# A change to a kernel

A Trainium2 kernel in raw Bass. Each change is traced through the code before it is run; then its result is given, and at the end why.

## The inputs

From the reference program:

~~~python
D_MODEL = 1024
BATCH = 1
SEQ = 256
DEPTH = 2
CTX_LEN = 256
GRID_W = 64
N_EVEN = (DEPTH + 1) // 2
N_ODD = DEPTH // 2
N_MOD = 9
D_FF = 2816
EPS = 1e-6
DA_HEADS = 4
DA_HD = 64
DA_VD = 2 * DA_HD
ML_HEADS = 4
ML_QK = 64
ML_V = 128
ML_CONV = 3
GLA_HEADS = 4
GLA_K = 128
GLA_V = 256
GLA_RANK = 16
GLA_TAU = 16.0
CHUNK = 64
Q_BLOCK = 128
ROPE_BASE = 10000.0
ROPE_AXIS = DA_HD // 2
EVEN_SPLITS = (DA_HEADS * 2 * DA_HD, DA_HEADS * 2 * DA_HD, DA_HEADS * DA_VD,
               2 * ML_HEADS * ML_QK, ML_HEADS * ML_V, ML_HEADS * ML_V, 4 * ML_HEADS)
EVEN_IN = sum(EVEN_SPLITS)
ODD_SPLITS = (GLA_HEADS * GLA_K, GLA_HEADS * GLA_K, GLA_HEADS * GLA_V, GLA_HEADS * GLA_V, 2 * GLA_RANK)
ODD_IN = sum(ODD_SPLITS)
_first_inputs = first_inputs
_narrow_inputs = first_inputs
N_MIXERS = 3
ROPE_THETA = 10000.0
LN_EPS = 1e-5
RMS_EPS = 1e-6
D_FF_2 = 4 * D_MODEL
MLA_HEADS = 8
MLA_Q_RANK = 512
MLA_KV_RANK = 256
MLA_NOPE = 128
MLA_ROPE = 64
MLA_V = 128
NA_HEADS = 16
def setup_inputs(seed=0):
    out = dict(first_inputs(seed))
    for name, value in second_inputs(seed + 1).items():
        if name != "x":
            out[name + "_2"] = value
    return out
def setup_inputs(seed=0):
    import zlib
    import numpy as np
    out = dict(_drawn_inputs(seed))
    spreads = {}
    factors = {'mlstm_conv_b': 3.464,
     'mlstm_norm_g': 3.177,
     'mla_q_norm_2': 8.0,
     'mla_kv_norm_2': 8.0,
     'na_b_qkv_2': 8.0,
     'na_rpb_2': 8.0}
    for name, (base, spread) in spreads.items():
        noise = np.random.default_rng([zlib.crc32(name.encode()), seed]).standard_normal(out[name].shape)
        drawn = base * np.exp(spread * noise) if base else spread * noise
        out[name] = jnp.asarray(drawn.astype(out[name].dtype))
    for name, factor in factors.items():
        out[name] = (out[name] * factor).astype(out[name].dtype)
    return out
~~~

## The kernel

This version passes the check below. Parts that the changes do not touch are left out, as marked.

~~~python
import math
from contextlib import ExitStack
import numpy as np
import concourse.bass as bass
from concourse import mybir
from concourse.alu_op_type import AluOpType as ALU
F32 = mybir.dt.float32
F32R = mybir.dt.float32r
BF16 = mybir.dt.bfloat16
ACT = mybir.ActivationFunctionType
AX = mybir.AxisListType
P = 128
D = 1024
DT = D // P
NC_TOK = 256
NX_TOK = 256
T = NC_TOK + NX_TOK
TT = T // P
# ... lines 19 to 25 left out
SLOTS, LAG = 7, 2
ADA_SLOTS = 6
HD = 64
# ... lines 29 to 34 left out
GLA_CHUNK = 64
def constant_table():
    parts, at, n = [], {}, 0
    def put(name, a):
# ... lines 39 to 41 left out
        parts.append(full)
# ... lines 43 to 109 left out
def chunks(up, down, sizes):
    n_up, out, at, done = len(up) // len(down), [], 0, 0
    for n in sizes:
        blocks = down[at:at + n].reshape(n, P, DT, P).transpose(2, 0, 1, 3).reshape(n, 8, P, P)
        at += n
        out += [up[done * n_up:(at + AHEAD) * n_up], blocks.transpose(0, 2, 1, 3).reshape(n, P, SLAB)]
        done = at + AHEAD
    return np.concatenate(out)
STREAM = [("ffn00", 66), ("even_mqk", 4), ("even_gates", 1), ("even_mv", 4), ("even_qk", 8), ("even_v", 4),
          ("even_mo", 4), ("even_out", 8), ("ffn01", 66),
          ("ffn10", 66), ("odd_k", 4), ("odd_rank", 1), ("odd_q", 4), ("odd_tm", 8), ("odd_r", 8), ("odd_out", 8), ("ffn11", 66),
          ("mla_down", 7), ("mla_uk0", 1), ("mla_v0", 1), ("mla_pe", 2), ("mla_uq0", 2),
          ("mla_uq2", 2), ("mla_uk1", 1), ("mla_v1", 1), ("mla_out", 8), ("mlp0", 64),
          ("na_k", 8), ("na_q", 5), ("na_v0", 4), ("na_q5", 3), ("na_v1", 4), ("na_out", 8), ("mlp1", 64)]
N_SLABS = sum(n for _, n in STREAM)
AHEAD = 1
SIZES = {"ffn00": (8, 7, 7), "ffn01": (8, 7, 7), "ffn10": (8, 7, 7), "ffn11": (22,), "mlp0": (8, 8, 8, 8), "mlp1": (32,)}
def weight_stream(a):
# ... lines 128 to 134 left out
    q, k, v, mqk, mv, mo, g = np.split(f("even_w_in")[0], np.cumsum([512] * 6), axis=1)
# ... lines 136 to 139 left out
    q, k, v, r, lr = np.split(f("odd_w_in")[0], np.cumsum([512, 512, 1024, 1024]), axis=1)
# ... lines 141 to 186 left out
CTX_PART, LAT_PART, BOTH = 0, 1, 2
COLS = (CTX, LAT, slice(0, T))
STREAMS_OF = ((0,), (1,), (0, 1))
FFN = {
    "ffn00": ("swiglu", 24, 60, BOTH),
    "ffn01": ("swiglu", 84, 60, BOTH),
    "ffn10": ("swiglu", 144, 60, BOTH),
    "ffn11": ("swiglu", 0, 0, LAT_PART),
    "mlp0": ("relu2", 204, 36, BOTH),
# ... lines 196 to 198 left out
NORMS = {
    "n00": ("inputs", (0, 1), 0, 0, 1, 0),
    "n01": ("ffn00", (0, 1), 0, 3, 4, 8),
    "n02": ("even_out", (0, 1), 0, 6, 7, 16),
    "n10": ("ffn01", (0, 1), 72, 0, 1, 24),
    "n11": ("ffn10", (0, 1), 72, 3, 4, 32),
# ... lines 205 to 213 left out
LAYER_NORMS = {"ln00": ("mla_out", 0, 0), "ln01": ("mlp0", 0, 1), "ln10": ("na_out", 1, 0), "ln11": ("mlp1", 1, 1)}
NORM_AFTER = {"ffn00": "n01", "even_out": "n02", "ffn01": "n10", "ffn10": "n11", "odd_out": "n12", "ffn11": "final",
              "mla_out": "ln00", "mlp0": "ln01", "na_out": "ln10", "mlp1": "ln11"}
GATES = {
    "ffn00": (0, 2, 0.5), "even_out": (0, 5, 1.0), "ffn01": (0, 8, 0.5),
    "ffn10": (72, 2, 0.5), "odd_out": (72, 5, 1.0), "ffn11": (72, 8, 0.5),
    "mla_out": (144, 2, 1.0), "mlp0": (144, 5, 1.0), "na_out": (192, 2, 1.0), "mlp1": (192, 5, 1.0),
}
OUTS = {"even_out": BOTH, "odd_out": LAT_PART, "mla_out": BOTH, "na_out": LAT_PART}
# ... lines 223 to 240 left out
H_OF = {
    "ffn00": "n00", **{n: "n01" for n in ("even_mqk", "even_gates", "even_mv", "even_qk", "even_v", "even_mo")}, "even_out": "even_y", "ffn01": "n02", "ffn10": "n10",
    **{n: "n11" for n in ("odd_k", "odd_rank", "odd_q", "odd_r", "odd_tm")}, "odd_out": "odd_y", "ffn11": "n12", "mla_down": "p00", "mla_v0": "mla_c", "mla_v1": "mla_c", "mla_out": "mla_y", "mlp0": "p01", "na_q": "p10", "na_k": "p10",
# ... lines 244 to 256 left out
def down_slab(f, c, block):
    return SLAB0[f] + ups_at(f, c + 1) * n_up(f) + chunk_at(f, c) + block // 8
# ... lines 259 to 262 left out
H_LAST = {
    "n01": [last_up("ffn00")] * 2, "even_y": [SLAB0["even_out"] - 1] * 2, "n02": [("out", "even_out", DT - 1, 1, p) for p in (0, 1)],
    "n10": [last_up("ffn01")] * 2, "n11": [last_up("ffn10")] * 2, "odd_y": [SLAB0["odd_r"] - 1, None],
    "n12": [None, SLAB0["odd_out"] - 1], "p00": [("out", "odd_out", DT - 1, 1, 1), last_up("ffn11")],
    "mla_c": [SLAB0["mla_uk0"] - 1] * 2, "mla_y": [SLAB0["mla_v1"] - 1] * 2,
    "p01": [("out", "mla_out", DT - 1, 1, p) for p in (0, 1)], "p10": [last_up("mlp0")] * 2,
    "na_y": [None, SLAB0["na_out"] - 1], "p11": [None, ("out", "na_out", DT - 1, 1, 1)],
}
H_LAST_FIRST = {"mla_y": (4, SLAB0["mla_uq2"] + 1)}
def part_of(stage):
    return FFN[stage][3] if stage in FFN else OUTS[stage]
def bank_cols(p, s):
    return COLS[s] if p == BOTH else slice(0, NC_TOK)
def n_keys(qt):
    return NC_TOK if qt < NC_TOK // P else T
MOD_GROUPS = [0, 16] + [first + g for _, first, n, _ in FFN.values() for g in range(0, n, ADA_GROUP)]
def mods_key(first, n):
    return max(g for g in MOD_GROUPS if g <= first + n - 1)
def skewed(n, names, more=lambda u: ()):
    for turn in turns(n, names, more):
        yield from turn
def turns(n, names, more=lambda u: ()):
    rest = []
    for i in range(n + len(names) - 1):
        now, due = [], [r.pop(0) for r in rest if r]
        for k in range(len(names) - 1, -1, -1):
            if 0 <= i - k < n:
                if names[k]:
                    now.append((names[k], i - k) if isinstance(names[k], str) else (*names[k], i - k))
                if k == len(names) - 1:
                    now += due
                    rest.append(list(more(i - k)))
        yield now
    while any(rest):
        yield [r.pop(0) for r in rest if r]
def in_turns(*lanes):
    lanes = [list(lane) for lane in lanes]
    for i in range(max(len(lane) for lane in lanes)):
        for lane in lanes:
            if i < len(lane):
                yield from lane[i]
def weave(pieces, groups):
    for i in range(max(len(pieces), len(groups))):
        if i < len(pieces):
            yield from pieces[i]
        if i < len(groups):
            yield from groups[i]
def flat(pieces):
    for piece in pieces:
        yield from piece
class Ring:
    def __init__(self, first, n):
        self.first, self.n, self.i = first, n, -1
    def next(self):
        self.i = (self.i + 1) % self.n
        return self.first + self.i
def part_done(p, *slabs):
    return [("done", s) for s in slabs if p != CTX_PART]
def up_pieces(f, h, p, ring):
    if FFN[f][0] == "swiglu":
        a, b = ring.next(), ring.next()
        s = up_slab(f, h, 0)
        yield [("up", f, h, 0, p, a), ("silu", f, h, p, a), *part_done(p, s)]
        yield [("up", f, h, 1, p, b), ("mult", f, h, p, b), ("hidden", f, h, p), ("hidden_low", f, h, p), *part_done(p, s + 1)]
    else:
        a = ring.next()
        yield [("up", f, h, 0, p, a), ("relu", f, h, p, a), ("hidden", f, h, p), ("hidden_low", f, h, p), *part_done(p, up_slab(f, h, 0))]
def down_piece(f, c, k, p, ring, square):
    bank, n = ring.next(), SIZES[f][c]
    done = [down_slab(f, c, b) for b in range(k * n, k * n + n) if b % 8 == 7]
    steps = [("down", f, c, k, p, bank), ("add", f, (f, c, k), k, p, bank), *part_done(p, *done)]
    return steps + [(square, NORM_AFTER[f], k, s) for s in STREAMS_OF[p]] if square else steps
def square_step(stage):
    return "add_mean" if NORM_AFTER[stage] in LAYER_NORMS else "square"
def ffn_pieces(f, ring, head, tail):
    p, sizes, per = FFN[f][3], SIZES[f], n_up(f)
    first = [[piece for h in range(head // per) for piece in up_pieces(f, h, part, ring)] for part in (0, 1)]
    body = []
    for c, n in enumerate(sizes):
        for h in range(ups_at(f, c), ups_at(f, c + 1)):
            if h >= head // per:
                body += up_pieces(f, h, p, ring)
        last = c == len(sizes) - 1
        for k in range(DT - tail if last else DT):
            body.append(down_piece(f, c, k, p, ring, square_step(f) if last else None))
    end = [[down_piece(f, len(sizes) - 1, k, part, ring, square_step(f)) for k in range(DT - tail, DT)] for part in (0, 1)]
    return first, body, end
def with_ada(f, body):
    _, first, n, _ = FFN[f]
    over, at = len(body) - 6, 0
    for i, piece in enumerate(body):
        cut = next((j for j, step in enumerate(piece) if step[0] in ("hidden_low", "done")), len(piece))
        yield from piece[:cut]
        while at < n and at * over < (i + 1) * n:
            yield "ada", first + at
            at += 1
            if at % ADA_GROUP == 0 or at == n:
                yield "mods", first + (at - 1) // ADA_GROUP * ADA_GROUP, (at - 1) % ADA_GROUP + 1
        yield from piece[cut:]
def out_piece(name, k, half, p, ring):
    bank = ring.next()
    halves = OUT_HALVES.get(name)
    slab = SLAB0[name] + (4 * half + k // 2 if halves else k)
    done = part_done(p, slab) if not halves or k % 2 else []
    final = half == 1 or not halves
    squares = [(square_step(name), NORM_AFTER[name], k, s) for s in STREAMS_OF[p]] if final else []
    return [("out", name, k, half, p, bank), ("add", name, (name, k, half), k, p, bank), *done, *squares]
def out_pieces(name, ring, tail):
    body = [out_piece(name, k, 0, OUTS[name], ring) for k in range(DT - tail)]
    return body, [[out_piece(name, k, 0, part, ring) for k in range(DT - tail, DT)] for part in (0, 1)]
def fm_slab(name, j):
    return SLAB0["na_q5"] + j - 5 if name == "na_q" and j >= 5 else SLAB0[name] + j
def fm_signal(name, j):
    return "fm_dve" if j % 2 or name == "na_q" else "fm_act"
def fm_piece(name, j, p, ring):
    bank = ring.next()
    return [("fm", name, j, p, bank), ("fm_copy", name, j, p, bank), *part_done(p, fm_slab(name, j))]
def fm_pieces(name, ring, head=0):
    places, parts = FM[name]
    first = [[fm_piece(name, j, part, ring) for j in range(head)] for part in (0, 1)]
    return first, [fm_piece(name, j, parts[j], ring) for j in range(head, len(places))]
def tm_pieces(name, ring, only=None):
    k_slabs, groups = TM[name][2:]
    for n, g in enumerate(groups):
        if only is not None and g != only:
            continue
        for half in (0, 1):
            banks = ring.next(), ring.next()
            for i in range(k_slabs):
                s = SLAB0[name] + n * k_slabs + i
                yield [("tm", name, g, half, i, s, banks), ("tm_copy", name, g, half, i, s, banks), *part_done(half, s)]
def tm_tile_pieces(name, g, n, ring):
    k_slabs = TM[name][2]
    first = SLAB0[name] + TM[name][3].index(g) * k_slabs
    for tt in range(TT):
        half, t = divmod(tt, 2)
        bank = ring.next()
        banks = (None, bank) if t else (bank, None)
        for at in range(0, k_slabs, n):
            yield [(kind, name, g, half, i, first + i, banks) for kind in ("tm", "tm_copy") for i in range(at, at + n)] + [
                ("done", first + i) for i in range(at, at + n) if tt == TT - 1]
def in_groups(steps, sizes):
    steps, out = list(steps), []
    for n in sizes:
        out.append(steps[:n])
        steps = steps[n:]
    return out + [steps]
def ada_norm_groups(tag, p):
    tiles = [(name, tag, k, p) for name, k in skewed(DT, ("scaled", None, "put_low"))]
    return [[("sum", tag, p), ("mean", tag, p)], *in_groups(tiles, (4, 5))]
def plain_tiles(tag, p):
    return [(name, tag, k, p) for name, k in skewed(DT, ("plain", None, "plain_put"))]
def layer_norm_groups(tag, p):
    return [[("mean_sum", tag, p), ("centre", tag, p)], [], [("sum", tag, p), ("mean", tag, p), ("layer_norm", tag, p)]]
def layer_and_plain_groups(tag, plain, p):
    return layer_norm_groups(tag, p) + in_groups(plain_tiles(plain, p), (6,))
PRODUCTS = ("fm", "tm", "out", "uq", "uk")
def beside(units, pieces):
    late = []
    for turn, first in units:
        yield from turn
        yield from late
        piece = (pieces.pop(0) if pieces else None) or []
        yield from (step for step in piece if step[0] in PRODUCTS)
        late = [step for step in piece if step[0] not in PRODUCTS]
        yield from first
    yield from late
def apart(units, name):
    for turn in units:
        yield [s for s in turn if s[0] != name], [s for s in turn if s[0] == name]
def even_steps():
    ring = Ring(0, 6)
# ... lines 435 to 437 left out
    ring = Ring(4, 2)
# ... lines 439 to 482 left out
def odd_steps():
    ring = Ring(0, 6)
    yield from fm_pieces("odd_rank", ring)[1][0]
    groups = [[("gla_decay0", 0, 4, 5)], [("gla_decay1", 0)], [("gla_decay2", 0)], [("gla_decay3", 0)], [], [("gla_factors", 0)]]
    first = Ring(0, 4)
    yield from weave(fm_pieces("odd_q", first)[1] + list(tm_pieces("odd_tm", first, 0)), groups)
    ring = Ring(4, 2)
    r = fm_pieces("odd_r", ring)[1]
    pieces = list(tm_pieces("odd_tm", ring, 1)) + r[:4] + [None, r[4], None, r[5], None, r[6], None, r[7], None, None]
    outs = [out_piece("odd_out", k, 0, LAT_PART, ring) for k in range(DT)]
    steps = [step for hd in range(4) for step in gla_steps(hd)]
    yield from beside([(step, []) for step in steps[:21]], pieces)
    yield from beside([(step, []) for step in steps[21:]], outs)
    yield "gla_out", 3
    yield "gla_square", 3
    yield from flat(outs)
    yield "gla_sum", 3
    yield "mean", ("gla", 3), LAT_PART
    yield "swish", 3
    yield "gla_norm", 3
def uq_slab(i):
    return SLAB0["mla_uq0"] + i if i < 2 else SLAB0["mla_uq2"] + i - 2 if i < 4 else SLAB0["mla_pe"] + i - 4
def uq_pieces(i, ring):
    for t in range(2):
        bank = ring.next()
        yield [("uq", i, t, bank), ("uq_copy", i, t, bank), *([("done", uq_slab(i))] if t else [])]
def uk_pieces(i, ring):
    for t in range(4):
        bank = ring.next()
        yield [("uk", i, t, bank), ("uk_copy", i, t, bank), *([("done", SLAB0[f"mla_uk{i}"])] if t == 3 else [])]
def pair_turns(kind, n, per):
    for i in range(n + 3):
        turn = []
        if i > 2 and (i - 2) % per == 0:
            turn += [("weigh", kind, 2 * ((i - 2) // per) - 2), ("weigh", kind, 2 * ((i - 2) // per) - 1)]
        if 0 <= i - 2 < n:
            turn.append((f"{kind}_turn", i - 2))
        if 0 <= i - 1 < n:
            turn.append((f"{kind}_normalise", i - 1))
        yield turn, [(f"{kind}_scores", i)] if i < n else []
def both(*pieces):
    return [step for piece in pieces for step in piece]
def mla_steps(down, ring):
    square, add = (lambda tag, k: ("small_square", tag, k)), (lambda tag, k: ("small_sum", tag, k))
    yield from [square("mla_kv", 0), square("mla_kv", 1)]
    yield from down[0]
    yield from [add("mla_kv", 0), add("mla_kv", 1), square("mla_q", 0), square("mla_q", 1), ("mean", "mla_kv", BOTH)]
    yield from down[1]
    yield from [add("mla_q", 0), add("mla_q", 1), square("mla_q", 2), square("mla_q", 3)]
    yield from [("mla_norm", "mla_kv", 0), ("mla_norm", "mla_kv", 1), ("rope", "mla_k", 0, 7)]
    uk = list(uk_pieces(0, ring))
    yield from uk[0]
    yield from [add("mla_q", 2), add("mla_q", 3), ("mean", "mla_q", BOTH)]
    yield from flat(uk[1:])
    yield from weave(list(tm_pieces("mla_v0", ring)), [[("mla_norm", "mla_q", k)] for k in range(4)])
    pe = [piece for i in (4, 5) for piece in uq_pieces(i, ring)]
    q0, q1 = list(uq_pieces(0, ring)), list(uq_pieces(1, ring))
    yield from flat(pe)
    yield "rope", "mla_q", 0, 6
    yield "rope", "mla_q", 1, 7
    yield from q0[0]
    yield "rope", "mla_q", 2, 6
    yield "rope", "mla_q", 3, 7
    yield from flat([q0[1], *q1])
    ring = Ring(4, 2)
    q2, q3, uk = uq_pieces(2, ring), uq_pieces(3, ring), uk_pieces(1, ring)
    pieces = [next(which) for which in (q2, uk, q2, uk, q3, q3, uk, uk)] + list(tm_tile_pieces("mla_v1", 1, 1, ring))
    pieces += [out_piece("mla_out", k, 0, BOTH, ring) for k in range(DT)]
    yield from beside(list(pair_turns("mla", 4 * TT, TT)), pieces)
    yield from flat(pieces)
def na_steps(ring):
    yield from flat(tm_pieces("na_v0", ring))
    ring = Ring(4, 2)
    pieces = [*(fm_piece("na_q", j, LAT_PART, ring) for j in range(5, 8)), *tm_tile_pieces("na_v1", 1, 2, ring), None]
    pieces += [out_piece("na_out", k, 0, LAT_PART, ring) for k in range(DT)]
    units = list(pair_turns("na", 16, 2))
    for t in range(1, 8):
        units[2 * t - 2][0].append(("na_rpb", t))
        units[2 * t - 1][0].append(("na_bias", t))
    units[11][0].extend(("na_put", k) for k in range(4))
    yield from beside(units, pieces)
# ... lines 564 to 570 stand in the diff
        yield "ada", n
    yield "inputs",
    for n in range(ADA_SLOTS, 16):
        yield "ada", n
        if n >= 16 - SLOTS:
            yield "fetch", n - 16 + SLOTS
        if n == 12:
            for p in (0, 1):
                for k in range(DT):
                    yield "first_square", "n00", k, p
                yield "mean", "n00", p
    yield "split", 0
    yield "mods", 0, 16
    yield "scales", "n00"
    first, *tiles = ada_norm_groups("n00", 0)
    yield from weave([[("split", s)] for s in range(1, SLOTS - LAG)], tiles)
    first, *tiles = ada_norm_groups("n00", 1)
    yield from weave(head[0], tiles)
    for n in range(16, 24):
        yield "ada", n
    yield "mods", 16, 8
    yield "gates", "ffn00"
    yield "lambda",
    yield from flat(head[1])
    yield from with_ada("ffn00", body)
    yield "scales", "n01"
    yield from flat(tail_c)
    yield from weave(tail_l, ada_norm_groups("n01", 0))
    head, _ = fm_pieces("even_mqk", ring, 4)
    yield "ml_masks",
    yield from weave(head[0], ada_norm_groups("n01", 1))
    yield "gates", "even_out"
    yield from flat(head[1])
    yield from even_steps()
    ring = Ring(0, 6)
    tail_c, tail_l = [[out_piece("even_out", k, 1, part, ring) for k in range(DT)] for part in (0, 1)]
    yield "cond", "ffn01", 0
# ... lines 608 to 614 stand in the diff
    yield from flat(head[1])
    yield from with_ada("ffn01", body)
# ... lines 617 to 623 stand in the diff
    yield "gates", "ffn10"
    yield from flat(head[1])
    yield from with_ada("ffn10", body)
    yield "scales", "n11"
    yield from flat(tail_c)
    yield from weave(tail_l, ada_norm_groups("n11", 0))
    head, _ = fm_pieces("odd_k", ring, 4)
    yield "gla_gate",
    yield from weave(head[0], ada_norm_groups("n11", 1))
    yield "ctx2",
    yield "gates", "odd_out"
    yield from flat(head[1])
    yield from odd_steps()
    yield "scales", "n12"
    ring = Ring(0, 6)
    yield from flat([out_piece("odd_out", k, 1, LAT_PART, ring) for k in range(DT)])
    yield from flat(ada_norm_groups("n12", 1))
    yield "gates", "ffn11"
    _, body, _ = ffn_pieces("ffn11", ring, 0, 0)
    yield from flat(body[:6])
    yield "scales", "p00"
    yield from weave(body[6:], in_groups(plain_tiles("p00", 0), [1] * 15))
    head, body = fm_pieces("mla_down", ring, 5)
    yield from weave(head[0][:1], [[("sum", "final", 1), ("mean", "final", 1)], [("final_norm",)], plain_tiles("p00", 1)])
    yield from flat(head[0][1:])
    yield "gates", "mla_out"
    yield from flat(head[1])
    yield from mla_steps(body, ring)
    ring = Ring(0, 6)
    tail_c, tail_l = [[out_piece("mla_out", k, 1, part, ring) for k in range(DT)] for part in (0, 1)]
    yield "cond", "mlp0", 1
# ... lines 655 to 661 stand in the diff
    yield from flat(head[1])
    yield from with_ada("mlp0", body)
    yield "scales", "p10"
    yield from flat(tail_c)
    yield from weave(tail_l, layer_and_plain_groups("ln01", "p10", 0))
    head, body = fm_pieces("na_k", ring, 5)
    yield "na_bv",
    yield "na_rpb", 0
    yield from weave(head[0], layer_and_plain_groups("ln01", "p10", 1))
    yield "gates", "na_out"
    yield from flat(head[1])
    yield from flat(body)
    yield "na_bias", 0
    yield from flat(fm_pieces("na_q", ring)[1][:5])
    yield from na_steps(ring)
    ring = Ring(0, 6)
    yield "scales", "p11"
    yield from flat([out_piece("na_out", k, 1, LAT_PART, ring) for k in range(DT)])
    yield from flat(layer_and_plain_groups("ln10", "p11", 1))
    yield "gates", "mlp1"
    _, body, _ = ffn_pieces("mlp1", ring, 0, 0)
    yield from flat(body)
    yield from flat(layer_norm_groups("ln11", 1))
    yield "store",
def schedule():
    for step in order():
        if step[0] == "done":
            if step[1] + SLOTS < N_SLABS:
                yield "fetch", step[1] + SLOTS
            if step[1] + SLOTS - LAG < N_SLABS:
                yield "split", step[1] + SLOTS - LAG
        else:
            yield step
class Signal:
    def __init__(self, sem):
        self.sem, self.value, self.at = sem, 0, {}
SIGNALS = (
    "inputs", *(f"raw{i}" for i in range(SLOTS)), "cond", *(f"{n}{i}" for n in ("ada", "ada_first") for i in range(ADA_SLOTS)), "ml_masks",
    "gla_gate", "ctx2", "na_bv", "rpb0", "rpb1", "stored",
    "gemm", "summed", "swapped", "gates_turned", "scored", "turned", "weighed", "squares_added", "g_spread",
    "spread", "decay_in", "keys_turned", "inner_scored", "state_in", "inner_out", "chunk_in", "chunk_out",
    "split_high", "split_low", "cond_silu", "ada_dot", "mods", "scales", "gates", "squared", "added", "mean", "root", "rstd",
    "scaled", "h_high", "h_low", "silu", "relu", "relu_squared", "hidden_raw", "hidden_high", "hidden_low", "x_new",
    "x_final", "x_scaled", "plain", "centred", "ln_scaled", "ln_out", "fm_act", "fm_dve", "tm_act", "tm_dve",
    "gate_act", "gate_dve", "fcol", "floor_act", "lambda_dve", "lambda_act", "rope_sin", "rope_cos", "roped",
    "conv_act", "conv_dve", "conv_out", "out_gate", "maxed", "exped", "turn_copy", "recip", "first_scaled", "combined",
    "weigh_copy", "ml_masked", "ml_weighted", "ml_den", "even_mean", "even_root", "even_rstd",
    "even_scaled", "even_normed", "swish", "decay_act", "decay_dve", "decay_pool", "factor_act", "factor_dve",
    "factor_pool", "keys_copy", "inner_masked", "state_dve", "gla_copy", "gla_scaled", "gla_normed", "mla_scaled",
    "uq_out", "uk_out", "weights", "na_bias", "na_biased",
)
class Tally:
    def take(self, *args, **kwargs):
        return self
    matmul = transpose = activation = tensor_tensor = tensor_scalar = tensor_copy = tensor_reduce = reciprocal = take
    scalar_tensor_tensor = tensor_tensor_scan = tensor_tensor_reduce = dma_start = nop = wait_ge = then_inc = take
class Lane:
    def __init__(self, m, engine):
        self.m, self.do, self.passed = m, engine, {}
    def wait_ge(self, name, key):
        if self.m.counting:
            return
        signal = self.m.signals[name]
        value = signal.at[key]
        if self.passed.get(name, 0) < value:
            self.passed[name] = value
            self.do.wait_ge(signal.sem, value)
    def mark(self, name, *keys, step=1):
        signal = self.m.signals[name]
        signal.value += step
        if self.m.counting:
            for key in keys:
                signal.at[key] = signal.value
        return signal.sem, step
class Model:
    def __init__(self, nc, stack, w, out):
        self.nc, self.stack, self.w, self.out = nc, stack, w, out
        self.signals = {n: Signal(stack.enter_context(nc.semaphore(n))) for n in SIGNALS}
        self.c_at = constant_table()[1]
        self.s_at, n_small = small_at()
        sb = self.sb
        self.const = sb("const", (P, max(b for _, b in self.c_at.values())))
        self.small = sb("small", (P, n_small))
        self.x = sb("x_res", (P, DT, T))
        self.hh = sb("h_high", (P, DT, T), F32R)
        self.hl = sb("h_low", (P, DT, T), F32R)
        self.mods = sb("mods", (P, 240, 2))
        self.scales = sb("scales", (P, DT, 2))
        self.gates = sb("gates", (P, DT, 2))
        self.rstd = sb("rstd", (P, T))
        self.fcol = sb("fcol", (P, 2 * TT * 8))
        self.floor = sb("floor", (P, TT * 8))
        self.neg_lam = sb("neg_lam", (P, 4))
        self.cols = [sb(f"cols{i}", (P, 8)) for i in range(6)]
        with ExitStack() as own:
            self.low = [sb(f"split_low{i}", (P, SLAB), F32R, own=own) for i in range(SLOTS)]
        self.raw = [sb(f"raw{i}", (P, SLAB)) for i in range(SLOTS)]
        self.high = [sb(f"split_high{i}", (P, SLAB), F32R) for i in range(SLOTS)]
        self.temp = [sb(f"temp{i}", (P, T)) for i in range(6)]
        self.acc = self.temp[5]
        self.squares = [sb(f"square{i}", (P, T)) for i in range(2)]
        self.ada_col = sb("ada_col", (P, 16, 2))
        self.bank = [stack.enter_context(nc.psum_tensor(f"bank{i}", [P, 512], F32)) for i in range(8)]
        self.ada, self.cond, self.hidden, self.hidden_low, self.big = {}, {}, {}, {}, {}
        for f in FFN:
            with ExitStack() as own:
                self.feed_forward_memory(f, own)
        with ExitStack() as own:
            self.big["even"] = self.sb("even_big", (P, 35, T), own=own)
            self.masks = self.sb("ml_masks", (P, 2 * 3 * P), own=own)
        with ExitStack() as own:
            self.big["odd"] = self.sb("odd_big", (P, 33, T), own=own)
            self.gla_kt = [self.sb(f"gla_kt{i}", (P, T), own=own) for i in range(2)]
            self.gate_w = self.sb("gla_gate", (48, 512), own=own)
# ... lines 776 to 812 left out
def stage_of(name):
    return name if name == "na_q" else name.split("_")[0]
def chunk_of(f, h):
    return max(c for c in range(len(SIZES[f])) if chunk_at(f, c) <= h)
def ada_stage(n):
    return "ffn00" if n < 84 else "ffn01" if n < 144 else "ffn10" if n < 204 else "mlp0"
REGION = {"ffn01": ("h_low", ("even_y", 7)), "ffn10": ("x_new", ("ffn01", 7)), "mlp0": ("h_low", ("mla_y", 7)),
          "even": ("x_new", ("ffn00", 7)), "odd": ("x_new", ("ffn10", 7)), "na": ("x_new", ("mlp0", 7))}
# ... lines 821 to 831 left out
def wait_for_h_free(lane, tag, p, k):
    n, last = H_LAST_FIRST.get(tag, (0, None))
    if k < n:
        lane.wait_ge("gemm", last)
# ... lines 836 to 839 left out
def sync_program(m, sp):
    do, w = sp.do, m.w
    def inputs():
        do.dma_start(m.small[:, :], w["small"]).then_inc(*sp.mark("inputs", step=16))
        do.dma_start(m.const[:, :], w["constants"]).then_inc(*sp.mark("inputs", step=16))
        do.dma_start(m.x[:, :, :], w["tokens"]).then_inc(*sp.mark("inputs", "all", step=16))
    def fetch(s):
        if s >= SLOTS:
            sp.wait_ge("gemm", s - SLOTS)
        do.dma_start(m.raw[s % SLOTS][:, :], w["weights"][s, :, :]).then_inc(*sp.mark(f"raw{s % SLOTS}", s, step=16))
    def cond(f, block):
        if f in REGION:
            sp.wait_ge(*REGION[f])
        do.dma_start(m.cond[f][:, :, :], w["cond"][:, 2 * block:2 * block + 2, :]).then_inc(*sp.mark("cond", f, step=16))
# ... lines 854 to 856 left out
    def ml_masks():
        sp.wait_ge(*REGION["even"])
        do.dma_start(m.masks[:, :], w["ml_masks"]).then_inc(*sp.mark("ml_masks", "all", step=16))
    def gla_gate():
        sp.wait_ge(*REGION["odd"])
        do.dma_start(m.carry[:, :], w["gla_carry"]).then_inc(*sp.mark("gla_gate", step=16))
        do.dma_start(m.gate_w[:, :], w["gla_gate"]).then_inc(*sp.mark("gla_gate", "all", step=16))
    def ctx2():
        sp.wait_ge("scaled", ("n11", DT - 1, CTX_PART))
        do.dma_start(m.x[:, :, CTX], w["ctx_2"]).then_inc(*sp.mark("ctx2", "all", step=16))
    def na_bv():
        sp.wait_ge(*REGION["na"])
        do.dma_start(m.bv[:, :], w["na_bv"]).then_inc(*sp.mark("na_bv", "all", step=16))
    def na_rpb(pair):
        rpb, n_r, n_c = w["na_rpb"], 15, 31
        sp.wait_ge(*REGION["na"])
        for c in range(2):
# ... lines 874 to 876 left out
            for r2 in range(2):
                at = bass.AP(rpb.tensor, hd * n_r * n_c + (4 + r2) * n_c + 15 - (GRID_W - 1), [[1, GRID_W], [n_c, NA_REL], [1, GRID_W]])
                do.dma_start(raw[r2 * GRID_W:(r2 + 1) * GRID_W, :].rearrange("p (m n) -> p m n", n=GRID_W), at).then_inc(
                    *sp.mark(f"rpb{c}", (hd, r2), step=16))
    def store():
        for k in range(DT):
            wait_for_x(sp, "ln11", k, LAT_PART)
        do.dma_start(m.out, m.x[:, :, LAT]).then_inc(*sp.mark("stored", "all", step=16))
        sp.wait_ge("stored", "all")
        do.nop()
    work = {"inputs": inputs, "fetch": fetch, "cond": cond, "ada": ada, "ml_masks": ml_masks, "gla_gate": gla_gate,
# ... lines 888 to 893 left out
def load_ada(m, lane, n):
# ... lines 895 to 899 left out
    lane.do.dma_start(m.ada[f][i][:, :], m.w["ada"][n, :, :]).then_inc(*lane.mark(ada_signal(n), n, step=16))
# ... lines 901 to 983 left out
def scalar_program(m, act):
    do, identity = act.do, ACT.Identity
    squares_busy = [None, None]
    def split(s):
        act.wait_ge(f"raw{s % SLOTS}", s)
        do.activation(m.high[s % SLOTS][:, :], m.raw[s % SLOTS][:, :], identity).then_inc(*act.mark("split_high", s))
# ... lines 990 to 1056 left out
        i, before = h % n_hidden(f), h - n_hidden(f)
# ... lines 1058 to 1273 left out
    work = {"split": split, "cond_silu": cond_silu, "square": square, "first_square": square, "centre": centre, "small_square": small_square, "mean": mean,
# ... lines 1275 to 1306 left out
X_SCALED = {"mla_out": "p00", "mlp0": "p01", "na_out": "p10", "mlp1": "p11"}
def vector_program(m, dve):
    do = dve.do
    last_low = [None]
    def split(s):
        i = s % SLOTS
# ... lines 1313 to 1457 left out
    def forget(n):
# ... lines 1459 to 1476 left out
        if n == 1:
            dve.wait_ge("gate_dve", "g")
            do.tensor_tensor_scan(rows(2), one.broadcast_to([8, T]), rows(0), NEG, ALU.mult, ALU.max).then_inc(*dve.mark("gate_dve", "left"))
            for c in (CTX, LAT):
                last = None if c.start == 0 else c.start - 1
                back = slice(c.stop - 1, last, -1)
# ... lines 1483 to 1718 left out
    work = {"split": split, "ada": ada, "mods": mods, "scales": scales, "gates": gates, "mean": mean, "scaled": scaled,
# ... lines 1720 to 1736 left out
def tensor_program(m, pe):
# ... lines 1738 to 1742 left out
    def products(out, terms, start=True, stop=True):
        for j, (wait, ah, al, bh, bl) in enumerate(terms):
# ... lines 1745 to 1748 left out
            last = do.matmul(out, al, bh, start=False, stop=stop and j == len(terms) - 1)
        return last
# ... lines 1751 to 1753 left out
    def h_product(bank, tag, s, p):
        free(bank)
        pe.wait_ge("split_low", s)
        return products(m.bank[bank][:, 0:T if p == BOTH else NC_TOK], [
            (("h_low", (tag, k, p) if p in H_PARTS.get(tag, (0, 1)) else (tag, k)), *columns_of(s % SLOTS, k), *m.h_term(k, p)) for k in range(DT)])
# ... lines 1759 to 1789 left out
    def down(f, c, k, p, bank):
        n, cols = SIZES[f][c], m.hidden_cols(f, p)
        free(bank)
        for t in range(n):
            b = k * n + t
            s, h = down_slab(f, c, b), chunk_at(f, c) + t
# ... lines 1796 to 1798 left out
            last = products(m.bank[bank][:, 0:T if p == BOTH else NC_TOK], [
                (None, *columns_of(s % SLOTS, b % 8), m.hidden[f][i][:, cols], m.hidden_low[f][i][:, cols])],
                start=t == 0, stop=t == n - 1)
            keys = [("x", f, c, k, p), ("down", f, c)] if t == n - 1 else []
            if b % 8 == 7:
                keys.append(s)
            if keys:
                last.then_inc(*pe.mark("gemm", *keys))
# ... lines 1807 to 1811 left out
    def out(name, k, half, p, bank):
        halves, tag = OUT_HALVES.get(name), H_OF[name]
        keys = [("x", name, k, half, p), *(("out", name, k, half, part) for part in STREAMS_OF[p])]
        if halves:
# ... lines 1816 to 1818 left out
            terms = [(("h_low", (tag, first + i)), *columns_of(s % SLOTS, k % 2 * 4 + i), *m.h_term(first + i, OUT_H.get(name, p))) for i in range(4)]
            last = products(m.bank[bank][:, 0:T if p == BOTH else NC_TOK], terms)
            keys += [s] if k % 2 else []
        else:
            s = SLAB0[name] + k
            last = h_product(bank, tag, s, p)
            keys.append(s)
        last.then_inc(*pe.mark("gemm", *keys))
        read[bank] = "x_new", ("x", name, k, half, p)
    def tm(name, g, half, i, s, banks):
        stage, (_, first, k_slabs, _) = stage_of(name), TM[name]
        pe.wait_ge("split_low", s)
        for t in range(2):
# ... lines 1832 to 1838 left out
            for k in range(2):
                at = first + 2 * i + k
                hh, hl = m.h_term(at)
                terms.append((("h_low", (H_OF[name], at)), hh[:, c], hl[:, c], *columns_of(s % SLOTS, k, 512)))
            last = products(m.bank[bank][:, :], terms, start=i == 0, stop=i == k_slabs - 1)
            if i == k_slabs - 1:
                last.then_inc(*pe.mark("gemm", ("tm", name, g, tt), s))
                read[bank] = "tm_dve" if stage == "na" or t == 0 else "tm_act", (name, g, tt)
            elif t:
                last.then_inc(*pe.mark("gemm", s))
# ... lines 1849 to 1852 left out
    def forget(n):
# ... lines 1854 to 1857 left out
        for i, r in enumerate((1, 3)):
            for tt in range(TT):
                last = do.transpose(m.bank[7][:, (TT * i + tt) * 8:(TT * i + tt + 1) * 8], m.rows(r)[:, tt * P:(tt + 1) * P],
                                    m.C("ident")[0:8, 0:8])
        last.then_inc(*pe.mark("gates_turned", "all"))
# ... lines 1863 to 1883 left out
    def turn(kind, u, bank, temp, n):
        nk = n // P
        free(bank)
        for kt in range(nk):
            last = do.transpose(m.bank[bank][:, kt * P:(kt + 1) * P], temp[:, kt * P:(kt + 1) * P], m.C("ident"))
        last.then_inc(*pe.mark("turned", (kind, u)))
# ... lines 1890 to 1896 left out
    def pair_turn(kind, u, n):
        for c in range(2):
# ... lines 1899 to 1901 left out
            for kt in range(n // P):
                last = do.transpose(m.bank[bank][:, kt * P:(kt + 1) * P], m.temp[2 * (u % 3) + c][:, kt * P:(kt + 1) * P], m.C("ident"))
            last.then_inc(*pe.mark("turned", (kind, u, c)))
# ... lines 1905 to 1909 left out
    def na_weigh(pair):
# ... lines 1911 to 1915 left out
        for kt in range(TT):
            for c in range(2):
                hd = 2 * pair + c
                last = do.matmul(m.bank[6][HD * c:HD * c + HD, 0:NX_TOK], vals[:, kt, hd * HD:(hd + 1) * HD],
                                 m.big["na"][:, NA_WT[c] + kt, LAT], start=kt == 0, stop=kt == TT - 1)
        last.then_inc(*pe.mark("weighed", ("na", 2 * pair), ("na", 2 * pair + 1)))
        read[6] = "weigh_copy", ("na", 2 * pair + 1)
    def weigh(kind, hd):
# ... lines 1924 to 1934 left out
        for kt in range(TT):
            c = slice(0 if kt < NC_TOK // P else NC_TOK, T)
            last = do.matmul(m.bank[bank][:, c], vals[:, kt, col + hd * P:col + (hd + 1) * P], m.big[stage][:, at + kt, c],
                             start=kt == 0, stop=kt == TT - 1)
        last.then_inc(*pe.mark("weighed", (kind, hd)))
# ... lines 1940 to 1979 left out
    def gla_keys(hd):
        for d in range(2):
            pe.wait_ge("factor_pool", (hd, d))
            free(2 * d)
            for tt in range(TT):
                kd = gla_kd(m, hd, d, tt // 2)
                last = do.transpose(m.bank[2 * d][:, tt * P:(tt + 1) * P], kd[:, tt % 2 * P:(tt % 2 + 1) * P], m.C("ident"))
            last.then_inc(*pe.mark("keys_turned", (hd, d)))
# ... lines 1988 to 1990 left out
    def gla_scores(hd):
        for d in range(2):
# ... lines 1993 to 1995 left out
            for tile in range(2):
                c = slice(tile * P, (tile + 1) * P)
                last = do.matmul(m.bank[bank][:, c], gla_qk(m, hd, d, 1)[:, c], gla_qk(m, hd, d, 0)[:, c], start=True, stop=True)
            last.then_inc(*pe.mark("inner_scored", (hd, d)))
            read[bank] = "inner_masked", (hd, d, 1)
    def gla_state(hd):
        wait_for_tm("odd_tm", hd // 2)
        for d in range(2):
            pe.wait_ge("keys_copy", (hd, d))
            free(2 * d)
            for tt in range(2):
                last = do.matmul(m.bank[2 * d][:, 0:256], m.gla_kt[d][:, tt * P:(tt + 1) * P], v(hd, tt, 0, 256), start=tt == 0, stop=tt == 1)
            last.then_inc(*pe.mark("state_in", (hd, d)))
# ... lines 2009 to 2011 left out
    def gla_inner(hd):
        o = m.bank[6 + hd % 2]
        free(6 + hd % 2)
        for d in range(2):
            a_t = m.temp[4 + d][:, 256:512]
            for tile in range(2):
                pe.wait_ge("inner_masked", (hd, d, tile))
                for et in range(2):
                    last = add_to_out(o[:, et * 256 + tile * P:et * 256 + (tile + 1) * P], v(hd, 2 + tile, et * P, P),
                                      a_t[:, tile * P:(tile + 1) * P], start=d == tile == et == 0)
            last.then_inc(*pe.mark("inner_out", (hd, d)))
    def gla_chunk(hd, n):
# ... lines 2024 to 2033 left out
        for d, c in enumerate(at):
            state = m.temp[4 + d]
            pe.wait_ge("state_dve", (hd, d, n - 1))
            for et in range(2):
                last = add_to_out(o[:, et * 256 + c * GLA_CHUNK:et * 256 + (c + 1) * GLA_CHUNK], state[:, et * P:(et + 1) * P],
                                  gla_qk(m, hd, d, 0)[:, c * GLA_CHUNK:(c + 1) * GLA_CHUNK])
            last.then_inc(*pe.mark("chunk_out", (hd, d, n)))
# ... lines 2041 to 2044 left out
    def uq(i, t, bank):
# ... lines 2046 to 2048 left out
        products(m.bank[bank][:, :], [(("h_low", ("mla_c", k)), *columns_of(s % SLOTS, 2 * k + t), *m.h_term(k)) for k in range(4)]
                 ).then_inc(*pe.mark("gemm", ("uq", i, t), *([s] if t else [])))
        read[bank] = "uq_out", 2 * i + t
    def uk(i, t, bank):
# ... lines 2053 to 2055 left out
        products(m.bank[bank][:, :], [(("h_low", ("mla_c", 4 + k)), *columns_of(s % SLOTS, 4 * k + t), *m.h_term(4 + k)) for k in range(2)]
# ... lines 2057 to 2120 left out
~~~

## The check

Each version is built for the chip and then run in the instruction-level simulator with its race detector on. The run must end, and the outputs must be finite and agree with the reference within bounds. A version can fail by a data race, a semaphore race, a deadlock, NaN or inf, wrong values, a read of memory that it has not written, or a refusal by the build. The simulator fills memory that was never written with NaN and refuses most reads of bytes that still belong to an earlier tile. The race detector takes semaphore waits and drains, with what follows from them, as order. Queue order serves between TensorE's matmuls and transposes, except in the row-tile case below; on another engine it does not order a compute instruction's write after an earlier compute instruction's read, whatever the distance. It also counts as data races, when nothing orders them, two engines on one PSUM bank and 32-partition quadrant, reads included; two matmuls from different row tiles of one tiling mode into one bank and quadrant; and two Pool instructions in which different Q7 cores both read or both write the same 16 partitions, the cores being counted from each operand's start partition. A wait on an engine's compute instruction covers its earlier compute instructions. Most reads of SBUF or PSUM bytes last written under another tensor's name are refused, padding included.

## Change 1, to the kernel above

~~~diff
--- before.py
+++ after.py
@@ -564,7 +564,7 @@
     yield from flat(pieces)
 def order():
     ring = Ring(0, 6)
-    head, body, (tail_c, tail_l) = ffn_pieces("ffn00", ring, 4, 4)
+    head, body, (tail_c, tail_l) = ffn_pieces("ffn00", ring, 4, 6)
     yield "cond", "ffn00", 0
     yield "cond_silu", "ffn00"
     for n in range(ADA_SLOTS):
@@ -608,7 +608,7 @@
     yield "scales", "n02"
     yield from flat(tail_c)
     yield from weave(tail_l, ada_norm_groups("n02", 0))
-    head, body, (tail_c, tail_l) = ffn_pieces("ffn01", ring, 4, 4)
+    head, body, (tail_c, tail_l) = ffn_pieces("ffn01", ring, 4, 6)
     yield from weave(head[0], ada_norm_groups("n02", 1))
     yield "cond_silu", "ffn01"
     yield "gates", "ffn01"
@@ -617,7 +617,7 @@
     yield "scales", "n10"
     yield from flat(tail_c)
     yield from weave(tail_l, ada_norm_groups("n10", 0))
-    head, body, (tail_c, tail_l) = ffn_pieces("ffn10", ring, 4, 4)
+    head, body, (tail_c, tail_l) = ffn_pieces("ffn10", ring, 4, 6)
     yield "cond", "ffn10", 1
     yield from weave(head[0], ada_norm_groups("n10", 1))
     yield "cond_silu", "ffn10"
@@ -655,7 +655,7 @@
     yield "scales", "p01"
     yield from flat(tail_c)
     yield from weave(tail_l, layer_and_plain_groups("ln00", "p01", 0))
-    head, body, (tail_c, tail_l) = ffn_pieces("mlp0", ring, 5, 5)
+    head, body, (tail_c, tail_l) = ffn_pieces("mlp0", ring, 5, 6)
     yield from weave(head[0], layer_and_plain_groups("ln00", "p01", 1))
     yield "cond_silu", "mlp0"
     yield "gates", "mlp0"
~~~

### Trace

1. The diff, hunk by hunk.
 - Hunk 1: `ffn00` goes from tail 4 to 6, so more of the last chunk's `down` tiles are issued per stream. It touches `tail_c`, `tail_l`, ring banks 0 to 5, the weight slots `raw/split_high/split_low{0..6}`, and signals `gemm`, `split_low`, `x_new`.
 - Hunk 2: `ffn01`, 4 to 6, same objects.
 - Hunk 3: `ffn10`, 4 to 6, same objects.
 - Hunk 4: `mlp0`, 5 to 6, same objects, with chunk sizes (8, 8, 8, 8).

2. Shapes for `ffn00`. `body` gets `range(DT - tail)`, now k = 0, 1 in the last chunk. `end` gets k = 2..7, first for part 0 (`tail_c`), then for part 1 (`tail_l`). The last chunk has n = 7, and `down_slab` gives SLAB0 + 22*2 + 15 + block//8. Since SLAB0["ffn00"] is 0, its slabs are 59..65, which matches the 66 slabs in `STREAM`. Tile k uses blocks 7k..7k+6: k=2 has 14..20 (slabs 60, 61), k=5 has 35..41 (63, 64), k=6 has 42..48 (64, 65), k=7 has 49..55 (65).

3. Banks. A context piece writes columns 0..255 of one bank, and `ring.next()` cycles over six. `free(bank)` precedes each `down`, and its wait comes from the bank's recorded reader. Six pieces per part go round the ring exactly once. The tile split itself gives each bank one start and one stop group, so no accumulation is shared. The bank side holds, as far as the printed lines show.

4. Slab refill. `schedule()` turns `done` s into `fetch` s+7 and `split` s+5 (`SLOTS - LAG` = 5). Initial splits are 0 and `range(1, 5)`, so 0..4, and `done` 0 produces split 5. Each split therefore has one place in the order. `part_done` emits nothing for `CTX_PART`, so `tail_c` yields no `done` at all.

5. Question: are all slabs of `tail_c` split before it? In the body, k=0 has blocks 0..6 and none with b % 8 == 7. k=1 has blocks 7..13, and b=7 gives `done` 59. That emits split 64 and fetch 66. Slab 65 has been fetched (by `done` 58) but its split needs `done` 60, from b=15, in tile k=2. Tile k=2 is now in the tail, so `done` 60 is emitted only by the latent-part piece in `tail_l`.

6. The old count as a control: with tail 4 the body ran k=2 (`done` 60) and k=3 (b=23, `done` 61), so splits reached 66 before `tail_c`. The passing code thus had everything up to 65.

7. Following it on each engine. TensorE: context k=2..5 need slabs 60..64 and proceed. Context k=6 reaches block 48, slab 65, and needs its split. The wait lines inside `down` are among those left out; `h_product` shows the form `pe.wait_ge("split_low", s)`, and without such a wait the ordinary slab use could not be ordered. TensorE stops there.

8. Vector: its order is the adds for context k=2..7, then latent `add` k=2, and only then `split` 65, because `down_piece` builds `[("down"...), ("add"...), *part_done(...)]`. The context `add` for k=6 already depends on the `gemm` mark of the product that TensorE has not issued. The Trainium skill's TensorE page says MATMULs start and complete in program order, and its PSUM page calls the VectorE queue strict FIFO, so `split` 65 cannot overtake that add. `low` for slab 65 is never written, and `split_low` never reaches its value. Each side waits for the other on every schedule.

9. Could another line emit split 65? `with_ada` cuts pieces, adds `ada` and `mods` steps and keeps `done` steps. `weave(tail_l, ...)` starts after `flat(tail_c)`. No other `done` 60 exists, so nothing opens the cycle.

10. Remaining hunks. `ffn01` and `ffn10` have the same sizes and repeat the cycle: last body `done` is the first slab S of the chunk, splits reach S+5, context needs S+6. In `mlp0` n = 8, so tile k is slab S+k; the body does k=0, 1, splits reach S+6, and context k=7 needs S+7. With tail 5 `done` S+2 gave S+7. All four stages have the fault.

11. Weighing. The bank use looks sound; the split order does not. The first met is `ffn00`, near the end of the first feed-forward stage, certain on every schedule and before any wrong value could be stored. The forecast is a deadlock between TensorE's wait for slab 65 and Vector's context add.

Verdict before the run: it deadlocks (chance of passing: 3 in 100).

### Result

The version deadlocked.

~~~text
DeadlockException: Deadlock detected!
simulate(): machine quiescent with 48 timeline(s) still parked — deadlock:
  core 0 I-17151: parked on SemWait { wait: SyncWait { sync_type: semaphore, id: 166, ant_name: Some("x_new"), wait_mode: sem_ge_imm, wait_value: Some(41), wait_reg: None }, receive_overhead_ns: 4 }
  core 0 I-1910: parked on SemWait { wait: SyncWait { sync_type: semaphore, id: 146, ant_name: Some("split_low"), wait_mode: sem_ge_imm, wait_value: Some(66), wait_reg: None }, receive_overhead_ns: 29 }
~~~

## Trying a fix

Steps 5, 7 and 8 found it: `split_low` 66 is the 66th split, slab 65, and `x_new` 41 is likely context add k = 6. Step 10 gives the other stages. Before a context product needs its last slab, `schedule()` must issue that split once, keeping tail 6.

~~~diff
--- before.py
+++ after.py
@@ -685,11 +685,20 @@
     yield "store",
 def schedule():
+    issued = set()
     for step in order():
         if step[0] == "done":
             if step[1] + SLOTS < N_SLABS:
                 yield "fetch", step[1] + SLOTS
-            if step[1] + SLOTS - LAG < N_SLABS:
-                yield "split", step[1] + SLOTS - LAG
+            s = step[1] + SLOTS - LAG
+            if s < N_SLABS and s not in issued:
+                issued.add(s)
+                yield "split", s
         else:
+            if step[0] == "down" and step[4] == CTX_PART:
+                _, f, c, k, _, _ = step
+                s = down_slab(f, c, (k + 1) * SIZES[f][c] - 1)
+                if s not in issued:
+                    issued.add(s)
+                    yield "split", s
             yield step
 class Signal:
~~~

In `ffn00`, split 65 now comes before context k = 6, and its fetch was already issued by `done` 58. The set drops the later duplicate at `done` 60. The other swiglu stages match, and `mlp0` gets slab S+7 before k = 7. One split per stage moves earlier, so an ordering that rested on its old place in a left-out line could surface, as could a fault of the longer tail. Neither is visible in the printed lines. Chance of passing: 85 in 100.

The patched version passed the check.

The run confirms that early splits end the deadlock, with the full tails and all four stages reached; it was not run on a chip. The patch cures the fault and gives up none of the change: split 65 only moves from behind `done` 60 to the place before context k = 6. "The other swiglu stages match" holds for `ffn01` and `ffn10`; `ffn11` has no context part. The `x_new` reading is a guess at left-out lines. A `LAG` of 1 might also serve, untested.

## Why change 1 failed

The deciding rule comes from the code's issue order plus the Trainium skill's strict FIFO for ScalarE and VectorE: a split that stands behind an add cannot run before it. Until the change, the last full-width body tiles gave the `done` steps that released the last splits the context tail needed. A chip would hang too (not run).

The trace in hindsight. The forecast before the first run was right, and by the real cause. Steps 5 to 8 decided it, and their figures hold on a recount, as does the old tail of 4 in step 6. Step 7 rested on the left-out wait inside `down`; the `split_low` wait settles it. Step 3 rested on the unseen body of `free`. Step 8 followed only Vector, while the `x_new` wait likely shows Scalar blocked as well. The same fault predicted for `ffn01`, `ffn10` and `mlp0` was not reached in the failing run; the patched version's test on context `down` steps covers all four stages.

To carry over. When work moves from a part that releases buffer refills into one that does not, count the furthest slab the silent part reads against the last slab prepared before it, for each chunk size.
